# A change to a kernel

A Trainium2 kernel in Tile. Each change is traced through the code before it is run; then its result is given, and at the end why.

## The inputs

From the reference program:

~~~python
D_MODEL = 1024
BATCH = 1
SEQ = 512
DEPTH = 1
N_HEADS = 8
HEAD_DIM = 64
V_DIM = 2 * HEAD_DIM
ROPE_THETA = 10000.0
Q_BLOCK = 128
SSM_GROUP = 16
SSM_GROUPS = 32
SSM_WIDTH = SSM_GROUP * SSM_GROUPS
SSM_STATE = 64
DT_MIN = 0.001
DT_MAX = 0.1
D_FF = 2816
CONV_WIDTH = 3
EPS = 1e-6
QK_COLS = N_HEADS * 2 * HEAD_DIM
V_COLS = N_HEADS * V_DIM
GATE_COLS = 2 * D_MODEL
IN_COLS = 2 * QK_COLS + V_COLS + SSM_WIDTH + GATE_COLS
DEPTH_2 = 4
N_MIXERS = 4
N_CONV_LAYERS = (DEPTH_2 + 3) // 4
N_HGRN_LAYERS = (DEPTH_2 + 2) // 4
N_MLSTM_LAYERS = (DEPTH_2 + 1) // 4
N_SB_LAYERS = DEPTH_2 // 4
FFN_CONV = 3
CONV_WIDTH_2 = 31
HGRN_EXPAND = 128
HGRN_HEADS = D_MODEL // HGRN_EXPAND
HGRN_FDIM = HGRN_HEADS * HGRN_EXPAND
HGRN_VDIM = D_MODEL // HGRN_HEADS
HGRN_CHUNK = 32
MLSTM_INNER = 2 * D_MODEL
MLSTM_HEADS = 4
MLSTM_HDIM = MLSTM_INNER // MLSTM_HEADS
MLSTM_CONV = 4
MLSTM_QKV_BLOCK = 4
MLSTM_CHUNK = 64
SB_HEADS = 16
SB_HDIM = D_MODEL // SB_HEADS
SB_BLOCK = 128
def setup_inputs(seed=0):
    out = dict(first_inputs(seed))
    for name, value in second_inputs(seed + 1).items():
        if name != "x":
            out[name + "_2"] = value
    return out
def setup_inputs(seed=0):
    import zlib
    import numpy as np
    out = dict(_drawn_inputs(seed))
    spreads = {}
    factors = {'norm1_gain': 2.815,
     'q_norm_gain': 4.584,
     'k_norm_gain': 5.821,
     'lambda_q1': 32.119,
     'lambda_k2': 2.94,
     'subln_gain': 5.109,
     'ssm_a_re': 64.0,
     'ssm_a_im': 33.424,
     'ssm_log_dt': 200.0,
     'ssm_b_re': 47.256,
     'ssm_b_im': 47.584,
     'ssm_c_re': 47.488,
     'ssm_c_im': 47.208,
     'b_glu': 8.0,
     'norm2_gain': 3.805,
     'conv_b': 3.812,
     'ffn_conv_b_2': 6.234,
     'cc_b_pw1_2': 61.062,
     'cc_dw_b_2': 29.696,
     'cc_ln_g_2': 22.457,
     'cc_ln_b_2': 52.91,
     'cc_b_pw2_2': 12.086,
     'hg_lb_logits_2': 8.0,
     'hg_norm_g_2': 8.0,
     'ml_conv_b_2': 8.0,
     'ml_w_gates_2': 6.153,
     'ml_norm_g_2': 7.46,
     'ml_skip_2': 8.0}
    for name, (base, spread) in spreads.items():
        noise = np.random.default_rng([zlib.crc32(name.encode()), seed]).standard_normal(out[name].shape)
        drawn = base * np.exp(spread * noise) if base else spread * noise
        out[name] = jnp.asarray(drawn.astype(out[name].dtype))
    for name, factor in factors.items():
        out[name] = (out[name] * factor).astype(out[name].dtype)
    return out
~~~

## The kernel

This version passes the check below. Parts that the changes do not touch are left out, as marked.

~~~python
import math
from contextlib import ExitStack
from itertools import islice
import concourse.bass as bass
import concourse.tile as tile
import numpy as np
from concourse import mybir
F32 = mybir.dt.float32
F32R = mybir.dt.float32r
U8 = mybir.dt.uint8
AF = mybir.ActivationFunctionType
ALU = mybir.AluOpType
AX = mybir.AxisListType.X
PSUM = bass.MemoryType.PSUM
P = 128
T = 512
D = 1024
FF = 2816
# ... lines 19 to 21 left out
NEG = -1e30
NW = 4
NS = 47
NMIX = 10
HOLDS = (0, 0), (0, 0), (0, 8)
ZSILU = 4
ZEARLY = 20
POOLK = (3, 6)
SIG = 5
CONVS = ((8, 9),) * 5 + ((12, 6),) * 3
GSTEPS = (6, 2, 2, 6)
RSTEPS = (4, 6, 6)
FULL = ((0, 512),)
HALF = ((0, 256), (256, 256))
def const_arrays():
    p = np.arange(P)
    cols = {}
    cols["ident"] = np.eye(P)
    cols["s32"] = (p[:, None] % 32 == np.arange(32)[None, :])
    cols["quad"] = (p[:, None] // 4 == np.arange(32)[None, :])
    cols["mask_ts"] = np.where(p[None, :] > p[:, None], NEG, 0.0)
    cols["mask_st"] = np.where(p[:, None] > p[None, :], NEG, 0.0)
    cols["mask_sst"] = np.where(p[:, None] >= p[None, :], NEG, 0.0)
# ... lines 45 to 51 stand in the diff
        fold[4 + m, 1, :, m] = fold[12 + m, 1, :, m] = 1.0
    cols["fold"] = fold.reshape(P, 256)
    j, i, u = np.meshgrid(p // 32, np.arange(4), np.arange(4), indexing="ij")
    cols["span"] = (1.0 * ((i > j) & (u > j) & (u < i)) - 1.0 * ((i == j) & (u == j))).reshape(P, 16)
    inv = (1.0 / (10000.0 ** (np.arange(0, 64, 2, dtype=np.float32) / np.float32(64)))).astype(np.float32)
    ang = (np.arange(T, dtype=np.float32)[:, None] * inv[None, :]).astype(np.float32)
    c = np.cos(ang.astype(np.float64)).reshape(4, P, 32).transpose(1, 0, 2)
    s = np.sin(ang.astype(np.float64)).reshape(4, P, 32).transpose(1, 0, 2)
    cols["cos"] = c.reshape(P, 128)
    cols["sin"] = s.reshape(P, 128)
    off, where, parts = 0, {}, []
    for n, a in cols.items():
        a = np.asarray(a, np.float32)
        where[n] = (off, a.shape[1])
        off += a.shape[1]
        parts.append(a)
    return np.ascontiguousarray(np.concatenate(parts, 1)), where
class Ring:
    def __init__(self, tiles):
        self.t, self.i = tiles, 0
    def __call__(self):
        t = self.t[self.i % len(self.t)]
        self.i += 1
        return t
class Kern:
    def __init__(self, ctx, tc, a, consts, where):
# ... lines 78 to 84 left out
        self.banks = [psum.tile([P, T], F32, name=f"bank{i}") for i in range(8)]
        self.set_banks(mm=(0, 1, 2, 3), ax=(4, 5, 6, 7))
        keep = lambda n, dt=F32, w=T: self.const.tile([P, w], dt, name=n)
        many = lambda n, c, dt=F32, w=T: Ring([keep(f"{n}{i}", dt, w) for i in range(c)])
        self.raw = many("raw", 2, F32, 2048)
        self.wh, self.wl = many("wh", NW, F32R, 1024), many("wl", NW, F32R, 1024)
        self.rings = {"hf": many("hf", 6), "sq": many("sq", 2), "mix": many("mix", NMIX)}
        for n in ("vs", "qs", "m2", "var", "y0", "nb"):
            self.rings[n] = many(n, 1)
        self.rings["M"], self.rings["lnc"] = many("M", 2, F32, 48), many("lnc", 2, F32, 32)
        self.invx, self.matr = keep("invx", F32, P), keep("matr", F32R, 256)
        self.rings["edge"] = many("edge", 4, F32, 4)
        self.rings["st"] = many("st", 6, F32, 48)
        self.rings["vrow"] = many("vrow", 1)
        self.rings["cld"] = many("cld", 1, F32, 256)
        self.rings["R"] = many("R", 1, F32, 192)
        self.rings["vl"], self.rings["vm"] = many("vl", 2, F32, 256), many("vm", 2, F32, 296)
        mix = self.rings["mix"].t
        self.rings["ffn"], self.rings["am"], self.rings["acc"] = Ring(mix[:6]), Ring(mix[6:9]), Ring(mix[9:])
        self.temps = Ring(self.rings["mix"].t + self.rings["hf"].t)
        self.consts, self.where = consts, where
        n_p = sum(where[k][1] for k in ("ident", "s32", "quad"))
# ... lines 107 to 109 left out
        self.ident = self.c["ident"]
# ... lines 111 to 119 left out
    def set_banks(self, **names):
        self.bank = {k: Ring([self.banks[i] for i in v]) for k, v in names.items()}
    def cload(self, *names):
        o = self.where[names[0]][0]
        n = sum(self.where[k][1] for k in names)
        t = self.rings["cld"]()[:, 0:n]
        self.nc.sync.dma_start(out=t, in_=self.consts[:, o:o + n])
        return t
    def masks(self):
        if self.maskr is not None:
            return
        self.maskr = self.const.tile([P, 3, P], F32R, name="maskr")
        for i, m in enumerate(("mask_ts", "mask_st", "mask_sst")):
            self.nc.gpsimd.tensor_copy(out=self.maskr[:, i, :], in_=self.cload(m))
        self.identr = self.const.tile([P, P], F32R, name="identr")
        self.nc.gpsimd.tensor_copy(out=self.identr, in_=self.ident)
    def slot(self, name, dt=F32):
        return self.sp.tile([P, T], dt, tag="s", bufs=NS, name=name)
    def tmp(self, name="mix"):
        return self.rings[name]()
# ... lines 140 to 147 left out
    def col(self, shape, name, dt=F32):
        self.uid += 1
        n = int(np.prod(shape[1:]))
# ... lines 151 to 158 left out
    def psm(self):
        return self.bank["mm"]()
    def psa(self):
        return self.bank["ax"]()
    def vecs(self, aps, ring="vm"):
        nc = self.nc
        total = sum(ap.shape[0] for ap in aps)
        V = self.tmp(ring)[:, 0:total]
# ... lines 167 to 176 left out
        for b in range(0, total, T):
            n = min(T, total - b)
            rows = self.tmp("vrow").rearrange("p (a f) -> p a f", f=P)
            if n % P:
                nc.gpsimd.memset(rows[:, n // P, :], 0.0)
            for o, m, ap in todo:
                if b <= o < b + T:
                    o2 = o - b
                    nc.sync.dma_start(out=rows[o2 % P:o2 % P + m, o2 // P, :], in_=ap)
            ps = self.psa()
            for t in range((n + P - 1) // P):
                nc.tensor.transpose(out=ps[:, t * P:(t + 1) * P], in_=rows[:, t, :], identity=self.ident)
            nc.scalar.copy(out=V[:, b:b + n], in_=ps[:, :n])
        return outs
    def wload(self, w, k0, kt, c0, ncol, tok, eng):
# ... lines 192 to 194 left out
        nc.sync.dma_start(out=rv, in_=w[k0 * P:(k0 + kt) * P, c0:c0 + ncol].rearrange("(k p) n -> p k n", p=P))
        res = []
        n = ncol if tok else P if kt > 4 else 2 * P
        for i in range(kt // 4 if tok else ncol // n):
            src = rv[:, 4 * i:4 * i + 4, :] if tok else rv[:, :, i * n:(i + 1) * n]
            h, l = (t[:, :src.shape[1] * n].rearrange("p (k n) -> p k n", n=n) for t in (self.wh(), self.wl()))
            nc.scalar.copy(out=h, in_=src)
            eng.tensor_tensor(out=l, in0=src, in1=h, op=ALU.subtract)
            res += [(h, l)] if tok else [(h[:, :, c:c + P], l[:, :, c:c + P]) for c in range(0, n, P)]
        return res
    def split(self, src, hi, lo, eng="act"):
        nc = self.nc
        if eng == "act":
            nc.scalar.copy(out=hi, in_=src)
        else:
            nc.vector.tensor_copy(out=hi, in_=src)
        nc.vector.tensor_tensor(out=lo, in0=src, in1=hi, op=ALU.subtract)
    def mm3(self, out, wh, wl, xh, xl, start, stop):
        mm = self.nc.tensor.matmul
        i = mm(out=out, lhsT=wh, rhs=xh, start=start, stop=False)
        if self.mark is not None:
            self.after(i, self.mark)
        mm(out=out, lhsT=wl, rhs=xh, start=False, stop=False)
        return mm(out=out, lhsT=wh, rhs=xl, start=False, stop=stop)
    def wblock(self, w, kts, c0, ncol=256, tok=False, eng=None):
        res, k0 = [], 0
        for kt in kts:
            res.append((k0, kt, self.wload(w, k0, kt, c0, ncol, tok, eng or self.nc.vector)))
            k0 += kt
        return res
    def feat(self, blk, j, xh, xl, parts=FULL):
        n = sum(b[1] for b in blk)
        res = []
        for o, w in parts:
            ps = self.psm()[:, 0:w]
            c = slice(o, o + w)
            for k0, kt, tiles in blk:
                wh, wl = tiles[j]
                for k in range(kt):
                    self.mm3(ps, wh[:, k, :], wl[:, k, :], xh[k0 + k][:, c], xl[k0 + k][:, c],
# ... lines 235 to 237 left out
    def tok(self, blk, xh, xl):
        _, kt, tiles = blk[0]
        mm = self.nc.tensor.matmul
        for half in range(2):
            ps = self.psm().rearrange("p (t n) -> p t n", n=256)
            for t in range(2):
                tt = slice((2 * half + t) * P, (2 * half + t + 1) * P)
# ... lines 245 to 251 left out
        ps = self.psm()
        for k0, kt, tiles in blk:
# ... lines 254 to 260 left out
    def tok_steps(self, blk, xh, xl, use):
        _, kt, tiles = blk[0]
        mm = self.nc.tensor.matmul
        for half in range(2):
            ps = self.psm().rearrange("p (t n) -> p t n", n=256)
            for t in range(2):
                tt = slice((2 * half + t) * P, (2 * half + t + 1) * P)
# ... lines 268 to 276 left out
    def act(self, dst, parts, func=AF.Copy, **kw):
        for ps, o, w in parts:
# ... lines 279 to 286 left out
        mm = nc.tensor.matmul
# ... lines 288 to 331 left out
    def ln_scale(self, o, w, X, pool=POOLK):
# ... lines 333 to 335 left out
        m2, var = (self.tmp(n)[:, o:o + w] for n in ("m2", "var"))
        nc.scalar.activation(out=m2, in_=pm, func=AF.Square)
        def sub(k):
# ... lines 339 to 405 left out
    def load_back(self, tiles=range(8)):
# ... lines 407 to 409 left out
    def load_x(self, src, between=None):
# ... lines 411 to 413 left out
        for o, w in HALF:
# ... lines 415 to 424 left out
            for k in range(8):
                ps = self.psa()
                for t in range(2):
                    nc.tensor.transpose(out=ps[:, t * P:(t + 1) * P], in_=xt[t][k // 4][:, k % 4 * P:(k % 4 + 1) * P],
                                        identity=self.ident)
# ... lines 430 to 433 left out
    def store_x(self, dst):
        nc = self.nc
        for t in range(4):
            for h in range(2):
                ps = self.psa()
                for k in range(4):
                    nc.tensor.transpose(out=ps[:, k * P:(k + 1) * P], in_=self.X[h * 4 + k][:, t * P:(t + 1) * P],
                                        identity=self.ident)
# ... lines 442 to 447 left out
    def finish(self, dst, g, b):
        nc = self.nc
        mix = self.rings["mix"].t
        G, B = mix[6:8], mix[8:10]
        for rows, v in ((G, g), (B, b)):
# ... lines 453 to 456 left out
        xs, sums = {}, self.col([P, 4, 2, 2], "sums")
        def out(t, h):
            ps = self.psa()
            for k in range(4):
                nc.tensor.transpose(out=ps[:, k * P:(k + 1) * P], in_=self.X[h * 4 + k][:, t * P:(t + 1) * P],
                                    identity=self.ident)
# ... lines 463 to 469 left out
            m, m2, var, y, z = st[:, 0:2], st[:, 2:3], st[:, 3:4], st[:, 4:5], st[:, 5:6]
# ... lines 471 to 482 left out
    def silu_c(self, c_row):
        v, = self.vecs([c_row])
        self.cs = self.col([P, 8], "cs")
        nc, cs = self.nc, self.cs
# ... lines 487 to 490 left out
        self.exps.append(nc.scalar.activation(out=cs, in_=cs, func=AF.Exp))
        nc.vector.tensor_tensor(out=cs, in0=cs, in1=v, op=ALU.mult)
    def adaln(self, w, brow):
        nc = self.nc
        R = self.tmp("R")
        for blk in range(12):
# ... lines 497 to 503 left out
            tr = self.tmp("am")
# ... lines 505 to 508 left out
        ps = self.psa()
        Rv = R.rearrange("p (j r) -> p r j", r=4)
        for r in range(4):
            nc.tensor.matmul(out=ps[32 * r:32 * r + 32, :48], lhsT=self.c["s32"], rhs=Rv[:, r, :], start=True,
                             stop=True)
# ... lines 514 to 532 left out
        for ps, o, w in parts:
# ... lines 534 to 557 left out
    def conv_taps(self, part, w, b, j, width, dst, edge=None):
        nc = self.nc
        ps, o, n = part
        n1 = width - 1
        col = lambda s: w[:, n1 - s, j:j + 1]
        self.act(dst, [part], AF.Identity, scale=col(0), bias=b[:, j:j + 1])
# ... lines 564 to 572 left out
    def ffn(self, w_up, cw, cb, w_down, gate, stats=True, steps=None, emit=None, out=None):
        nc = self.nc
        hid = {}
        def up(jb):
            bg = self.wblock(w_up, [8], jb * 256)
            bv = self.wblock(w_up, [8], FF + jb * 256)
            halves = jb == 0
            dst = [self.tmp("ffn") for _ in range(4)]
# ... lines 581 to 598 left out
        def dn(k0, k1, last):
            xh, xl = ([hid[k][i] for k in range(k0, k1)] for i in range(2))
            wd = w_down[k0 * P:k1 * P, :]
            for nb in range(4):
                blk = self.wblock(wd, [k1 - k0], nb * 256)
                if last and nb == 2 and (stats or out is not None):
                    b2 = self.wblock(wd, [k1 - k0], 768)
                    if out is not None:
                        def use(i, part):
                            self.add_res(4 + i, [part], gate)
                            if i == 3:
                                for t in range(part[1] // P, (part[1] + part[2]) // P):
# ... lines 611 to 615 left out
                for jj in range(2):
                    n = nb * 2 + jj
                    self.add_res(n, self.feat(blk, jj, xh, xl), gate)
                    if last:
                        if emit is not None:
                            emit(n)
                        if out is not None and n == 3:
# ... lines 623 to 636 left out
        if steps is not None:
# ... lines 638 to 640 left out
    def proj_res(self, w, xh, xl, gate, mean=True, early=False):
        self.stats_begin(mean=mean)
        for n0 in (0, 4):
            b0, b1 = (self.wblock(w, [8], (n0 + i) * P) for i in (0, 2))
            tiles = [(b, jj) for b in (b0, b1) for jj in range(2)]
            if n0:
                self.down4(tiles, xh, xl, gate)
                break
            ts = [self.stat_tile(self.X[i]) for i in range(4)]
            def use(i, part):
                self.add_res(i, [part], gate)
                self.stat(*ts[i], part[1:])
            self.feats(tiles, xh, xl, use, early)
def weave(*gens):
    n = max(c for _, c in gens)
    done = [0] * len(gens)
    for i in range(n):
        for x, (g, c) in enumerate(gens):
# ... lines 659 to 661 left out
    for g, _ in gens:
        for _ in g:
            pass
def rope_tables(K, gain, name, scale):
# ... lines 666 to 668 left out
    AB = K.slot("AB" + name).rearrange("p (a t i) -> p a t i", a=2, i=64)
    A, B = AB[:, 0], AB[:, 1]
    cs = K.cload("cos", "sin").rearrange("p (a t i) -> p a t i", a=2, i=32)
    cos, sin = cs[:, 0], cs[:, 1]
    nc.gpsimd.tensor_scalar(out=g, in0=g, scalar1=scale, scalar2=None, op0=ALU.mult)
    lo, hi = slice(0, 32), slice(32, 64)
    bc = lambda x: x.unsqueeze(1).to_broadcast([P, 4, 32])
    nc.gpsimd.tensor_tensor(out=A[:, :, lo], in0=cos, in1=bc(g[:, lo]), op=ALU.mult)
    nc.gpsimd.tensor_tensor(out=A[:, :, hi], in0=cos, in1=bc(g[:, hi]), op=ALU.mult)
    nc.gpsimd.tensor_tensor(out=B[:, :, hi], in0=sin, in1=bc(g[:, lo]), op=ALU.mult)
    nc.gpsimd.tensor_scalar(out=g[:, hi], in0=g[:, hi], scalar1=-1.0, scalar2=None, op0=ALU.mult)
    nc.gpsimd.tensor_tensor(out=B[:, :, lo], in0=sin, in1=bc(g[:, hi]), op=ALU.mult)
    return A, B
def qk_heads(K, blk, tabs, name, out):
    nc = K.nc
    A, B = tabs
    rot = []
    for half, ps in enumerate(K.tok(blk, K.Hh, K.Hl)):
        q, m1, m2 = K.tmp("pair"), K.tmp("rot"), K.tmp("pair")
        flat = ps.rearrange("p t n -> p (t n)")
        nc.scalar.activation(out=m2, in_=flat, func=AF.Square)
        nc.scalar.copy(out=q, in_=flat)
        st = K.tmp("st")
        ms, y, z = st[:, 0:8], st[:, 8:16], st[:, 16:24]
        nc.vector.tensor_reduce(out=ms, in_=m2.rearrange("p (a i) -> p a i", i=64), axis=AX, op=ALU.add)
# ... lines 694 to 696 left out
        nc.vector.tensor_tensor(out=q3, in0=q3, in1=rs.unsqueeze(2).to_broadcast([P, 8, 64]), op=ALU.mult)
        q4, m14, m24 = (x.rearrange("p (t c i) -> p t c i", t=2, i=64) for x in (q, m1, m2))
        tt = slice(2 * half, 2 * half + 2)
        lo, hi = slice(0, 32), slice(32, 64)
        for dst, src, tab in ((m24[:, :, :, lo], q4[:, :, :, hi], B[:, tt, lo]),
                              (m24[:, :, :, hi], q4[:, :, :, lo], B[:, tt, hi])):
            nc.gpsimd.tensor_tensor(out=dst, in0=src, in1=tab.unsqueeze(2).to_broadcast([P, 2, 4, 32]), op=ALU.mult)
        nc.vector.tensor_tensor(out=m14, in0=q4, in1=A[:, tt, :].unsqueeze(2).to_broadcast([P, 2, 4, 64]),
                                op=ALU.mult)
        nc.vector.tensor_tensor(out=m1, in0=m1, in1=m2, op=ALU.add)
        rot.append(m1)
        yield
    for hh in range(2):
        pT = K.psm()
        for t in range(4):
            r = rot[t // 2][:, (t % 2) * 256 + hh * P:(t % 2) * 256 + (hh + 1) * P]
            nc.tensor.transpose(out=pT[:, t * P:(t + 1) * P], in_=r, identity=K.ident)
        x = K.slot(name + "T")
        nc.scalar.copy(out=x, in_=pT)
        out.append(x)
    yield
def lam_cols(K):
    nc, a = K.nc, K.a
    t = K.col([P, 4, 64], "lam")
    for i, n in enumerate(("lambda_q1", "lambda_k1", "lambda_q2", "lambda_k2")):
# ... lines 722 to 728 left out
    nc.vector.tensor_tensor(out=n, in0=s[:, 1:2], in1=s[:, 0:1], op=ALU.subtract)
    nc.vector.tensor_scalar(out=n, in0=n, scalar1=-0.2, scalar2=None, op0=ALU.add)
    return n
def diff_head(K, q, k, v, nlam, gcol, inv, dst):
    nc = K.nc
    mm = nc.tensor.matmul
    po = K.bank["po"]()
    for t in range(4):
        n = (t + 1) * P
        tt = slice(t * P, n)
        st = K.tmp("st")
        nm, sm = st[:, 0:2], st[:, 2:4]
        if t < 2:
            ps, pr = K.psa(), K.tmp("head")
            ps, pr = [ps[:, 0:n], ps[:, n:2 * n]], [pr[:, 0:n], pr[:, n:2 * n]]
        else:
            ps, pr = [K.psa()[:, 0:n] for _ in range(2)], [K.tmp("head")[:, 0:n] for _ in range(2)]
        for c in range(2):
            r = slice(c * 64, c * 64 + 64)
            mm(out=ps[c], lhsT=q[r, tt], rhs=k[r, :n], start=True, stop=False)
            mm(out=ps[c][:, tt], lhsT=K.identr, rhs=K.maskr[:, 0, :], start=False, stop=True)
            nc.vector.tensor_reduce(out=nm[:, c:c + 1], in_=ps[c], axis=AX, op=ALU.max, negate=True)
            nc.scalar.activation(out=pr[c], in_=ps[c], func=AF.Exp, bias=nm[:, c:c + 1],
# ... lines 752 to 754 left out
        nc.scalar.activation(out=pr[0], in_=pr[0], func=AF.Copy, scale=sm[:, 0:1])
        nc.vector.scalar_tensor_tensor(out=pr[0], in0=pr[1], scalar=sm[:, 1:2], in1=pr[0], op0=ALU.mult, op1=ALU.add)
        pT = K.psa()
        for s in range(t + 1):
            nc.tensor.transpose(out=pT[:, s * P:(s + 1) * P], in_=pr[0][:, s * P:(s + 1) * P], identity=K.ident)
        aT = K.tmp("head")
        nc.scalar.copy(out=aT[:, :n], in_=pT[:, :n])
        for s in range(t + 1):
            mm(out=po[:, tt], lhsT=v[:, s, :], rhs=aT[:, s * P:(s + 1) * P], start=s == 0, stop=s == t)
        if t < 3:
            yield
    sq = K.rings["sq"].t[1]
    nc.scalar.activation(out=sq, in_=po, func=AF.Square)
    pm = K.psa()
    mm(out=pm, lhsT=inv, rhs=sq, start=True, stop=True)
    var = K.tmp("var")
    nc.vector.tensor_scalar(out=var, in0=pm, scalar1=RMS_EPS, scalar2=None, op0=ALU.add)
    rs = K.rsqrt2(var, log=True)
    o = K.tmp("out") if dst is not None else K.rings["mix"].t[9]
    nc.vector.scalar_tensor_tensor(out=o, in0=po, scalar=gcol, in1=rs, op0=ALU.mult, op1=ALU.mult)
    if dst is not None:
        nc.sync.dma_start(out=dst, in_=o)
    yield
class SSM:
    def __init__(self, K, are, aim):
        nc, a = K.nc, K.a
        self.K = K
        small = Ring([K.tmp(n) for n in ("hf", "hf", "hf", "hf", "hf", "hf", "vs", "qs", "m2")])
        dtr = K.col([16, 2], "dtr")
        nc.sync.dma_start(out=dtr, in_=a["ssm_log_dt"][0].rearrange("(i g) -> i g", g=2))
        rows = small()[:16, 0:P]
        nc.gpsimd.tensor_copy(out=rows.rearrange("p (g s) -> p g s", g=2),
                              in_=dtr.unsqueeze(2).to_broadcast([16, 2, 64]))
        ps = K.psa()
        nc.tensor.transpose(out=ps[:, 0:16], in_=rows, identity=K.ident[:16, :16])
        dt = K.col([P, 16], "dt")
# ... lines 791 to 797 stand in the diff
        tt(ang[:, 0, :], aim, dt, ALU.mult)
        for w in range(1, 9):
            nc.gpsimd.tensor_scalar(out=ang[:, w, :], in0=ang[:, 0, :], scalar1=float(2 ** w), scalar2=None,
                                    op0=ALU.mult)
        n = small()[:, 0:144].rearrange("p (w i) -> p w i", i=16)
        big = 1.5 * 2.0 ** 23
        nc.gpsimd.tensor_scalar(out=n, in0=ang, scalar1=1.0 / (2 * math.pi), scalar2=None, op0=ALU.mult)
        nc.gpsimd.tensor_scalar(out=n, in0=n, scalar1=big, scalar2=None, op0=ALU.add)
        nc.gpsimd.tensor_scalar(out=n, in0=n, scalar1=big, scalar2=None, op0=ALU.subtract)
        c1 = 6.28125
        c2 = float(np.float32(np.round((2 * math.pi - c1) * 2 ** 20) / 2 ** 20))
        c3 = 2 * math.pi - c1 - c2
        for c in (c1, c2, c3):
# ... lines 811 to 827 stand in the diff
        nc.vector.reciprocal(out=den, in_=den)
        tt(cr, nr, are, ALU.mult)
        tt(x, ni, aim, ALU.mult)
        tt(cr, cr, x, ALU.add)
        tt(cr, cr, den, ALU.mult)
        tt(ci, ni, are, ALU.mult)
        tt(x, nr, aim, ALU.mult)
        tt(ci, ci, x, ALU.subtract)
        tt(ci, ci, den, ALU.mult)
        b = []
        for nm in ("ssm_b_re", "ssm_b_im"):
            t = small()[:, 0:256].rearrange("p (i c) -> p i c", c=16)
# ... lines 840 to 939 stand in the diff
    r1 = lambda n: a[n][0].rearrange("(r f) -> r f", f=P)
    r2 = lambda n: a[n][0].rearrange("k (r f) -> (k r) f", f=P)
    n1, are, aim = K.vecs([r1("norm1_gain"), a["ssm_a_re"][0].rearrange("(i g) s -> i (g s)", g=2),
                           a["ssm_a_im"][0].rearrange("(i g) s -> i (g s)", g=2)], ring="vl")
    w_in = a["w_in"][0]
    K.logexp(n1[:, 0:1], n1[:, 1:2])
    blk = []
    K.load_x(a["x"][0], lambda: blk.append(K.wblock(w_in, [8], 3072, eng=nc.gpsimd)))
    n2, sub, bglu, dcol, cw, cb = K.vecs([
        r1("norm2_gain"), r1("subln_gain"), r1("b_glu"), a["ssm_d"][0].rearrange("(q g) c -> q (g c)", q=4),
        r2("conv_w"), r1("conv_b")])
    for c, s in ((n1, -0.5), (n2, -0.5), (sub, -0.4)):
        nc.vector.tensor_scalar(out=c, in0=c, scalar1=s, scalar2=None, op0=ALU.mult)
    nbg = K.col([P, 4], "nbglu")
    nc.vector.tensor_scalar(out=nbg, in0=bglu, scalar1=-1.0, scalar2=None, op0=ALU.mult)
    K.rms_apply(n1, log=True)
    K.spill()
    mix = K.rings["mix"].t
    K.rings["rot"], K.rings["pair"] = Ring(mix[:2]), Ring(mix[2:5])
    K.rings["head"], K.rings["out"] = Ring(mix[5:8] + [K.slot("head")]), Ring([mix[8]] + [K.slot("out") for _ in range(2)])
    K.rings["glu"] = Ring(K.rings["hf"].t)
    u = []
    blk.append(K.wblock(w_in, [8], 3328, eng=nc.gpsimd))
# ... lines 963 to 969 left out
    def pair(p, q, k, v):
# ... lines 971 to 974 left out
        bv = K.wblock(w_in, [8], 2 * D + p * 256, tok=True)
        vt = K.slot("v0"), K.slot("v1")
        for half, ps in enumerate(K.tok(bv, K.Hh, K.Hl)):
            for jj in range(2):
                d = vt[jj].rearrange("p (t e) -> p t e", e=P)
                nc.scalar.copy(out=d[:, 2 * half:2 * half + 2, :], in_=ps[:, :, jj * P:(jj + 1) * P])
            yield
        v.extend(x.rearrange("p (t e) -> p t e", e=P) for x in vt)
    def heads(q, k, v):
        for hh in range(2):
            n = len(od)
            od.append(K.dram.tile([P, T], F32, name=f"od{n}") if n < 7 else None)
            yield from diff_head(K, q[hh], k[hh], v[hh], nlam, sub, inv, od[n])
    def gates():
        for n in range(8):
            blk = K.wblock(w_in, [8], 3584 + n % 2 * D + n // 2 * 256, eng=nc.gpsimd if n >= 5 else None)
            for jj in range(2):
                t = K.tmp("out")
                K.act(t, K.feat(blk, jj, K.Hh, K.Hl))
                gd.append(K.dram.tile([P, T], F32, name=f"gd{len(gd)}"))
                nc.sync.dma_start(out=gd[-1], in_=t)
                yield
    def recurrence():
        for q in range(4):
            yield from ssm.run(q, u, dcol)
    def logistic(x):
        e = K.tmp("glu")
        nc.scalar.activation(out=e, in_=x, func=AF.Abs)
        nc.scalar.activation(out=e, in_=e, func=AF.Exp, scale=-1.0)
        nc.scalar.activation(out=e, in_=e, func=AF.Ln, bias=1.0)
        nc.vector.scalar_tensor_tensor(out=x, in0=x, scalar=0.0, in1=e, op0=ALU.max, op1=ALU.add)
        K.exps.append(nc.scalar.activation(out=x, in_=x, func=AF.Exp, scale=-1.0))
    def sigmoids():
        for n in range(SIG):
# ... lines 1009 to 1011 left out
            nc.scalar.activation(out=e, in_=e, func=AF.Exp, scale=-1.0)
            nc.scalar.activation(out=e, in_=e, func=AF.Ln, bias=1.0)
            nc.vector.scalar_tensor_tensor(out=t, in0=t, scalar=0.0, in1=e, op0=ALU.min, op1=ALU.subtract)
            K.exps.append(nc.scalar.activation(out=t, in_=t, func=AF.Exp))
            yield
    def glu():
# ... lines 1018 to 1029 left out
        for nb in range(2):
            blk = K.wblock(a["w_glu"][0], [4], nb * 256)
            for jj in range(2):
                q = nb * 2 + jj
                s = K.tmp("glu")
                K.act(s, K.feat(blk, jj, gh, gl), AF.Identity, scale=-1.0, bias=nbg[:, q:q + 1])
# ... lines 1036 to 1045 left out
    for _ in pair(0, *st):
        pass
    K.masks()
    K.set_banks(mm=(0, 1, 2), y=(3,), po=(4,), ax=(5, 6, 7))
    K.logexp(u[3][:, 0:1], ssm.sw[:, 0, 0:1])
# ... lines 1051 to 1062 left out
    K.set_banks(mm=(0, 1, 2, 3), ax=(4, 5, 6, 7))
    K.rings["back"] = Ring(K.rings["hf"].t)
    def back(src):
        t = K.tmp("back")
        nc.sync.dma_start(out=t, in_=src)
        return t
    ts, oh, ol, ch, cl = ([] for _ in range(5))
    sg = lambda t: K.after(nc.scalar.activation(out=t, in_=t, func=AF.Sigmoid), *K.exps[-12:])
    for nb in range(4):
        blk = K.wblock(a["w_ssm_proj"][0], [4], nb * 256)
        for jj in range(2):
            ts.append(mix[len(ts)])
            t = ts[-1]
            if len(ts) > SIG:
                t = back(gd[4 * nb + 2 + jj])
                sg(t)
# ... lines 1079 to 1084 left out
    for nb in range(4):
        blk = K.wblock(a["w_attn_proj"][0], [8], nb * 256)
        for jj in range(2):
            t = back(gd[4 * nb + jj])
            sg(t)
# ... lines 1090 to 1097 left out
    K.ffn(a["w_up"][0], cw.rearrange("p (t j) -> p t j", j=44), cb, a["w_down"][0], None, stats=False, steps=steps,
          emit=emit)
def conformer(K, w1, b1, dw, dwb, lg, lb, w2, gate):
    nc = K.nc
    mm = nc.tensor.matmul
# ... lines 1103 to 1106 left out
    nc.vector.tensor_tensor(out=wl, in0=dw, in1=wh, op=ALU.subtract)
    dv, dhv, dlv = (x.rearrange("p (t j) -> p t j", j=8) for x in (dw, wh.bitcast(F32), wl))
# ... lines 1109 to 1112 left out
    def conv(j, u, parts, npe, npool):
        spe, spool = range(2, 2 * npe + 2, 2), range(31 - 2 * npool, 31, 2)
        sdve = [s for s in range(1, 31) if s not in spe and s not in spool]
        col = lambda s, v=dv: v[:, 30 - s, j:j + 1]
        dh, dl = [], []
        for i, s in enumerate(spe):
            if i % 4 == 0:
                n = min(4, npe - i)
                k0 = 32 - s - 2 * n
# ... lines 1122 to 1155 left out
    for jb in range(4):
        bg = K.wblock(w1, [8], D + jb * 256)
        ba = K.wblock(w1, [8], jb * 256)
        sg, us = [rsg() for _ in range(2)], [ru() for _ in range(2)]
# ... lines 1160 to 1168 left out
        K.feats([(b, jj) for jj in range(2) for b in (bg, ba)], K.Hh, K.Hl, use, jb in (0, 3))
# ... lines 1170 to 1185 left out
    K.proj_res(w2, yh, yl, gate, early=True)
def hgrn2(K, w_in, lbl, norm_g, w_out, gate):
# ... lines 1188 to 1220 left out
    def dense(hp, raw):
# ... lines 1222 to 1232 left out
        bv = K.wblock(w_in, [8], 2 * D + hp * 256, tok=True)
# ... lines 1234 to 1257 left out
    def core(h, q, f, g, v):
# ... lines 1259 to 1263 left out
        bc = ch(b)
# ... lines 1265 to 1284 left out
        A = Am[h % 2]
# ... lines 1286 to 1297 left out
        ps = K.psa()
# ... lines 1299 to 1302 left out
        nc.scalar.copy(out=A[0:64, :].rearrange("p (n c i) -> p n c i", c=2, i=64)[:, :, 1, :],
                       in_=ps[0:64, 0:256].rearrange("p (n i) -> p n i", i=64))
# ... lines 1305 to 1311 left out
        nc.scalar.copy(out=kT[:, 0:384], in_=pt[:, 0:384])
# ... lines 1313 to 1316 left out
        S = qq
# ... lines 1318 to 1327 left out
        sq, on = kk, kd
# ... lines 1329 to 1343 left out
    K.set_banks(mm=(0, 1, 2), ax=(3, 4, 5, 6, 7))
    cur = []
    for _ in dense(0, cur):
# ... lines 1347 to 1355 left out
    K.set_banks(mm=(0, 1, 2, 3), ax=(4, 5, 6, 7))
    K.load_back()
    K.proj_res(w_out, oh, ol, gate)
def mlstm(K, w_up, cw, cb, w4, wg, bg, ng, skip, w_down, gate):
# ... lines 1360 to 1366 left out
    def setup():
# ... lines 1368 to 1371 left out
        for x in range(3):
            t = K.temp()
            src = wg[x * 2048:(x + 1) * 2048, :].rearrange("(j g o) m -> g j (o m)", g=32, o=4)
# ... lines 1375 to 1393 left out
    def bd(dst, src):
# ... lines 1395 to 1402 left out
    K.set_banks(mm=(0, 1, 2, 3), ax=(4, 5, 6))
# ... lines 1404 to 1406 left out
    for jb in range(0, 8, 2):
        tiles = [(blk, jj) for blk in (K.wblock(w_up, [8], (jb + i) * 256) for i in range(2)) for jj in range(2)]
# ... lines 1409 to 1416 left out
        for j in range(jb * 2, jb * 2 + 4):
# ... lines 1418 to 1429 left out
            pv = K.psa()
# ... lines 1431 to 1436 left out
    K.set_banks(mm=(0, 1, 2, 3), ax=(4, 5, 6))
# ... lines 1438 to 1461 left out
    for _ in range(ZEARLY):
        next(zs)
    K.logexp((cur["z"] if ZSILU else x)[:, 0:1], x[:, 0:1])
    nc.scalar.copy(out=graw[:16, :], in_=pgate[:16, :])
# ... lines 1466 to 1504 left out
    mm = nc.tensor.matmul
# ... lines 1506 to 1511 left out
    def core(h, out):
# ... lines 1513 to 1524 left out
        S = [K.psa() for _ in range(4)]
# ... lines 1526 to 1561 left out
        mm(out=pmb, lhsT=K.ident[0:4, h:h + 1].to_broadcast([4, P]), rhs=m[0:4, :], start=True, stop=True)
        den, fl = K.tmp("var"), K.tmp("nb")
# ... lines 1564 to 1570 left out
        K.stats_begin(4, mat=inv)
# ... lines 1572 to 1621 left out
        K.set_banks(mm=(0, 1, 2, 3), ax=(4, 5, 6, 7))
# ... lines 1623 to 1629 left out
    K.set_banks(mm=(0, 1), pq=(2, 3), ax=(4, 5, 6, 7))
# ... lines 1631 to 1637 left out
        K.mark = nxt["S"]
        for _ in islice(p, a):
            pass
        K.mark = None
        for _ in c:
            pass
        K.mark = nxt["mm"]
        for _ in p:
            pass
        K.mark = None
        cur = nxt
    for _ in post(3, cur):
        pass
def stick(K, w_qkv, w_out, gate):
    nc = K.nc
    mm = nc.tensor.matmul
# ... lines 1654 to 1657 left out
    V = {}
# ... lines 1659 to 1661 left out
    def dense(i, out):
        pb, jj = i // 2, i % 2
        if jj == 0:
            V[pb] = [[rv().rearrange("p (t e) -> p t e", e=P) for _ in range(2)] for _ in range(2)]
            bv = K.wblock(w_qkv, [8], 2 * D + pb * 256, tok=True)
# ... lines 1667 to 1718 left out
        nc.scalar.copy(out=x[0:64, :], in_=po[0:64, :])
# ... lines 1720 to 1725 left out
    def split_o(t, new=lambda: K.slot("o", F32R)):
# ... lines 1727 to 1731 left out
        K.order(nc.sync.dma_start(out=t, in_=od[i]))
# ... lines 1733 to 1739 left out
        for k0, k1 in ((0, 2), (2, 6)):
# ... lines 1741 to 1745 left out
    K.set_banks(mm=(0, 1, 2), po=(3,), ax=(4, 5, 6, 7))
# ... lines 1747 to 1749 left out
    for _ in dense(0, cur):
# ... lines 1751 to 1763 left out
    K.set_banks(mm=(0, 1), po=(2, 3), ax=(4, 5, 6, 7))
# ... lines 1765 to 1771 left out
    K.set_banks(mm=(0, 1, 2, 3), ax=(4, 5, 6, 7))
# ... lines 1773 to 1775 left out
    K.stats_begin(vadd=nc.vector)
# ... lines 1777 to 1790 left out
        ps = K.psa()
# ... lines 1792 to 1799 left out
        ps = K.psm()[:, 0:n1]
        part4(n, ps, slice(o1, o1 + n1), range(8))
        done(n, (ps, o1, n1))
def second_block(K, first=0, last=3, src=None, dst=None):
    nc, a = K.nc, K.a
    def rows(name, *idx):
# ... lines 1806 to 1816 left out
    def cols(i, which):
# ... lines 1818 to 1851 left out
        for _ in steps:
# ... lines 1853 to 1857 left out
    for i in range(first, last + 1):
# ... lines 1859 to 1865 left out
        elif i == 2:
            cw, cb, ng, sk = K.vecs([rows("ml_conv_w_2", 0), rows("ml_conv_b_2"), rows("ml_norm_g_2"),
# ... lines 1868 to 1875 left out
        cw = V[i][3].rearrange("p (t j) -> p t j", j=44)
# ... lines 1877 to 1884 left out
    second_block(K, src=lambda steps, emit: first_block(K, steps, emit), dst=out[0])
# ... lines 1886 to 1904 left out
~~~

## The check

Each version is built for the chip and then run in the instruction-level simulator with its race detector on. The run must end, and the outputs must be finite and agree with the reference within bounds. A version can fail by a data race, a semaphore race, a deadlock, NaN or inf, wrong values, a read of memory that it has not written, or a refusal by the build. The simulator fills memory that was never written with NaN and refuses most reads of bytes that still belong to an earlier tile. Tile gives a tile its slot at its first write; tiles of one tag take their slots in the order in which the code first writes them, while other ready work may be reordered; a deadlock over slots is found when the kernel is built.

## Change 1, to the kernel above

~~~diff
--- before.py
+++ after.py
@@ -45,7 +45,6 @@
     cols["ntri"] = -1.0 * (p[:, None] >= p[None, :])
     cols["chunk"] = (p[:, None] <= p[None, :]) & (p[:, None] // 32 == p[None, :] // 32)
     cols["next"] = (p[:, None] // 32 + 1 == p[None, :] // 32) & (p[:, None] // 64 == p[None, :] // 64)
-    cols["half"] = ((p[:, None] // 16) % 2 == np.arange(P)[None, :] // 64)
     fold = np.zeros((P, 2, 4, 32))
     for m in range(4):
         fold[m, 0, :, m] = fold[8 + m, 0, :, m] = 1.0
@@ -791,7 +790,7 @@
         nc.scalar.activation(out=dt, in_=ps[:, 0:16], func=AF.Exp)
         tt = lambda o, x, y, op: nc.gpsimd.tensor_tensor(out=o, in0=x, in1=y, op=op)
         new = lambda n: K.col([P, 16], n)
-        mag = self.mag = new("mag")
+        mag = new("mag")
         tt(mag, are, dt, ALU.mult)
         nc.scalar.activation(out=mag, in_=mag, func=AF.Exp)
         ang = small()[:, 0:144].rearrange("p (w i) -> p w i", i=16)
@@ -811,17 +810,34 @@
             nc.vector.scalar_tensor_tensor(out=ang, in0=n, scalar=-c, in1=ang, op0=ALU.mult, op1=ALU.add)
         lim = 3.1415925
         nc.gpsimd.tensor_scalar(out=ang, in0=ang, scalar1=lim, scalar2=-lim, op0=ALU.min, op1=ALU.max)
-        tr = K.slot("trig")[:, 0:432].rearrange("p (a w i) -> p a w i", a=3, i=16)
-        self.cw, self.sw, self.nsw = tr[:, 0], tr[:, 1], tr[:, 2]
+        tr = K.slot("trig")
+        tv = tr[:, 0:288].rearrange("p (a w i) -> p a w i", a=2, i=16)
+        self.cw, self.sw = tv[:, 0], tv[:, 1]
         nc.scalar.activation(out=self.sw, in_=ang, func=AF.Sin)
         nc.scalar.activation(out=self.cw, in_=ang, func=AF.Sin, scale=0.5)
         tt(self.cw, self.cw, self.cw, ALU.mult)
         nc.gpsimd.tensor_scalar(out=self.cw, in0=self.cw, scalar1=-2.0, scalar2=1.0, op0=ALU.mult, op1=ALU.add)
-        nc.gpsimd.tensor_scalar(out=self.nsw, in0=self.sw, scalar1=-1.0, scalar2=None, op0=ALU.mult)
-        nr, ni, den, x, cr, ci = (new(m) for m in ("nr", "ni", "den", "x", "cr", "ci"))
-        tt(nr, mag, self.cw[:, 0, :], ALU.mult)
-        nc.gpsimd.tensor_scalar(out=nr, in0=nr, scalar1=-1.0, scalar2=None, op0=ALU.add)
-        tt(ni, mag, self.sw[:, 0, :], ALU.mult)
+        lam = tr[:, 288:448].rearrange("p (x k i) -> p x k i", x=2, i=16)
+        lr, li = self.lr, self.li = lam[:, 0], lam[:, 1]
+        nc.gpsimd.memset(lr[:, 0, :], 1.0)
+        nc.gpsimd.memset(li[:, 0, :], 0.0)
+        mk = mag
+        for w, k in enumerate((1, 2, 4)):
+            if w:
+                m2 = new(f"mag{k}")
+                tt(m2, mk, mk, ALU.mult)
+                mk = m2
+            tt(lr[:, k, :], mk, self.cw[:, w, :], ALU.mult)
+            tt(li[:, k, :], mk, self.sw[:, w, :], ALU.mult)
+        self.mag4 = mk
+        x = new("x")
+        for o, u0, u1, op in ((lr, lr, li, ALU.subtract), (li, li, lr, ALU.add)):
+            tt(x, u1[:, 2, :], li[:, 1, :], ALU.mult)
+            tt(o[:, 3, :], u0[:, 2, :], lr[:, 1, :], ALU.mult)
+            tt(o[:, 3, :], o[:, 3, :], x, op)
+        nr, den, cr, ci = (new(m) for m in ("nr", "den", "cr", "ci"))
+        ni = li[:, 1, :]
+        nc.gpsimd.tensor_scalar(out=nr, in0=lr[:, 1, :], scalar1=-1.0, scalar2=None, op0=ALU.add)
         tt(den, are, are, ALU.mult)
         tt(x, aim, aim, ALU.mult)
         tt(den, den, x, ALU.add)
@@ -840,100 +856,136 @@
             nc.sync.dma_start(out=t, in_=a[nm][0].rearrange("(i g) s c -> (g s) i c", g=2))
             b.append(t)
         bc = lambda v: v.unsqueeze(2).to_broadcast([P, 16, 16])
-        self.bb = []
         tmp = small()[:, 0:256].rearrange("p (i c) -> p i c", c=16)
-        for x0, x1, op in ((b[0], b[1], ALU.subtract), (b[1], b[0], ALU.add)):
-            bd = small()
-            nc.gpsimd.memset(bd, 0.0)
-            bv = bd.rearrange("p (i g c) -> p i g c", g=2, c=16)
-            r = small()[:, 0:256].rearrange("p (i c) -> p i c", c=16)
-            tt(r, x0, bc(cr), ALU.mult)
+        self.B = K.slot("ssmB").rearrange("p (x i c) -> p x i c", x=2, c=16)
+        for x, (x0, x1, op) in enumerate(((b[0], b[1], ALU.subtract), (b[1], b[0], ALU.add))):
+            tt(self.B[:, x], x0, bc(cr), ALU.mult)
             tt(tmp, x1, bc(ci), ALU.mult)
-            for g in range(2):
-                s = slice(64 * g, 64 * g + 64)
-                tt(bv[s, :, g, :], r[s], tmp[s], op)
-            ps = K.psa()
-            for q in range(4):
-                nc.tensor.transpose(out=ps[:, q * P:(q + 1) * P], in_=bd[:, q * P:(q + 1) * P], identity=K.ident)
-            self.bb.append(K.slot("bb"))
-            nc.scalar.copy(out=self.bb[-1], in_=ps)
-        self.cm = []
-        hm = K.cload("half")
-        for nm, sg in (("ssm_c_re", 1.0), ("ssm_c_im", -1.0)):
+            tt(self.B[:, x], self.B[:, x], tmp, op)
+        self.C = K.slot("ssmC").rearrange("p (x i c) -> p x i c", x=2, c=16)
+        for x, (nm, sg) in enumerate((("ssm_c_re", 1.0), ("ssm_c_im", -1.0))):
             rows = small().rearrange("p (q g s) -> p q g s", q=4, g=2)
             for g in range(2):
                 nc.sync.dma_start(out=rows[:, :, g, :], in_=a[nm][0].rearrange("(q j) c s -> (j c) q s", q=4))
-            half = hm.rearrange("p (g s) -> p g s", g=2).unsqueeze(1).to_broadcast([P, 4, 2, 64])
-            tt(rows, rows, half, ALU.mult)
             ps = K.psa()
             for q in range(4):
                 nc.tensor.transpose(out=ps[:, q * P:(q + 1) * P], in_=rows[:, q].rearrange("p g s -> p (g s)"),
                                     identity=K.ident)
-            t = K.slot("cm")
-            nc.scalar.activation(out=t, in_=ps, func=AF.Copy, scale=sg)
-            self.cm.append(t)
+            pv = ps.rearrange("p (i g c) -> p i g c", g=2, c=16)
+            for g in range(2):
+                s = slice(64 * g, 64 * g + 64)
+                nc.scalar.activation(out=self.C[s, x], in_=pv[s, :, g, :], func=AF.Copy, scale=sg)
         C = self.c32 = K.slot("c32").rearrange("p (i w) -> p i w", w=32)
         S = self.s32 = K.slot("s32").rearrange("p (i w) -> p i w", w=32)
-        f = small.t + [K.tmp("vrow"), K.rings["sq"].t[0]] + [K.slot("sw") for _ in range(2)]
-        self.tab = [[*f[2 * i:2 * i + 2], f[4][:, 256 * i:256 * i + 256]] for i in range(2)]
-        self.work = [f[5:9], f[9:13]]
         nc.gpsimd.memset(C[:, :, 0:1], 1.0)
         nc.gpsimd.memset(S[:, :, 0:1], 0.0)
         tmp = small()[:, 0:256].rearrange("p (i w) -> p i w", w=16)
         for lev in range(5):
-            w = 2 ** lev
-            cw, sw = (v[:, lev, :].unsqueeze(2).to_broadcast([P, 16, w]) for v in (self.cw, self.sw))
-            A, B = C[:, :, 0:w], S[:, :, 0:w]
-            for dst, u0, u1, op in ((C, A, B, ALU.subtract), (S, B, A, ALU.add)):
-                o = dst[:, :, w:2 * w]
-                tt(tmp[:, :, 0:w], u1, sw, ALU.mult)
-                tt(o, u0, cw, ALU.mult)
-                tt(o, o, tmp[:, :, 0:w], op)
-    def tables(self, i):
-        K = self.K
-        g = K.nc.gpsimd
-        C, S, tmp = self.tab[i % 2]
-        g.tensor_copy(out=C[:, 0:32], in_=self.c32[:, i, :])
-        g.tensor_copy(out=S[:, 0:32], in_=self.s32[:, i, :])
-        for lev in range(5, 9):
-            w = 2 ** lev
-            c, s, ns = (v[:, lev, i:i + 1] for v in (self.cw, self.sw, self.nsw))
-            for dst, u0, u1, k in ((C, C, S, ns), (S, S, C, s)):
-                o = dst[:, w:2 * w]
-                K.nc.scalar.activation(out=tmp[:, 0:w], in_=u1[:, 0:w], func=AF.Copy, scale=k)
-                K.nc.scalar.activation(out=o, in_=u0[:, 0:w], func=AF.Copy, scale=c)
-                g.tensor_tensor(out=o, in0=o, in1=tmp[:, 0:w], op=ALU.add)
-        return C, S
+            self.double(C, S, slice(0, 16), lev, tmp)
+        f = small.t + [K.tmp("vrow"), K.rings["sq"].t[0]]
+        self.work, self.cs, self.rho, self.tmp = f[0:4], f[4:6], f[6], f[7]
+        self.taps, self.bb = f[8], f[9:11]
+        self.bd, self.cd = ([K.slot(n) for _ in range(2)] for n in ("bd", "cd"))
+        self.c0 = K.slot("c0")
+        for t in (*self.bd, *self.cd, self.c0, self.taps, self.rho):
+            nc.gpsimd.memset(t, 0.0)
+    def double(self, C, S, tiles, lev, tmp):
+        tt = lambda o, x, y, op: self.K.nc.gpsimd.tensor_tensor(out=o, in0=x, in1=y, op=op)
+        w, n = 2 ** lev, tiles.stop - tiles.start
+        cw, sw = (v[:, lev + 2, tiles].unsqueeze(2).to_broadcast([P, n, w]) for v in (self.cw, self.sw))
+        A, B = C[:, :, 0:w], S[:, :, 0:w]
+        for dst, u0, u1, op in ((C, A, B, ALU.subtract), (S, B, A, ALU.add)):
+            o = dst[:, :, w:2 * w]
+            tt(tmp[:, :, 0:w], u1, sw, ALU.mult)
+            tt(o, u0, cw, ALU.mult)
+            tt(o, o, tmp[:, :, 0:w], op)
+    def tables(self, q):
+        tiles = slice(4 * q, 4 * q + 4)
+        C, S = (x.rearrange("p (j n) -> p j n", n=P) for x in self.cs)
+        for o, x in ((C, self.c32), (S, self.s32)):
+            self.K.nc.scalar.copy(out=o[:, :, 0:32], in_=x[:, tiles, :])
+        tmp = self.tmp[:, 0:256].rearrange("p (j n) -> p j n", n=64)
+        for lev in (5, 6):
+            self.double(C, S, tiles, lev, tmp)
+    def powers(self, src, q, k0, conj, dst):
+        tt = lambda o, x, y, op: self.K.nc.gpsimd.tensor_tensor(out=o, in0=x, in1=y, op=op)
+        t0, t1 = (self.tmp[:, o:o + 256].rearrange("p (k j c) -> p k j c", k=4, c=16) for o in (0, 256))
+        re, im = (src[:, x, 4 * q:4 * q + 4].unsqueeze(1).to_broadcast([P, 4, 4, 16]) for x in range(2))
+        lr, li = (v[:, k0:k0 + 4, 4 * q:4 * q + 4].unsqueeze(3).to_broadcast([P, 4, 4, 16])
+                  for v in (self.lr, self.li))
+        sub, add = (ALU.add, ALU.subtract) if conj else (ALU.subtract, ALU.add)
+        for d, x0, x1, op in ((dst[0], re, im, sub), (dst[1], im, re, add)):
+            dv = d.rearrange("p (k j g c) -> p k j g c", k=4, g=2, c=16)
+            tt(t0, x0, lr, ALU.mult)
+            tt(t1, x1, li, ALU.mult)
+            for g in range(2):
+                s = slice(64 * g, 64 * g + 64)
+                tt(dv[s, :, :, g, :], t0[s], t1[s], op)
+    def prepare(self, q):
+        K, nc = self.K, self.K.nc
+        self.tables(q)
+        self.powers(self.B, q, 0, False, self.bd)
+        for x in range(2):
+            ps = K.psa()
+            for k in range(4):
+                nc.tensor.transpose(out=ps[:, k * P:(k + 1) * P], in_=self.bd[x][:, k * P:(k + 1) * P], identity=K.ident)
+            nc.scalar.copy(out=self.bb[x], in_=ps)
+        self.powers(self.C, q, 1, True, self.cd)
+        c0 = self.c0[:, 0:256].rearrange("p (x j g c) -> p x j g c", x=2, g=2, c=16)
+        for g in range(2):
+            s = slice(64 * g, 64 * g + 64)
+            nc.gpsimd.tensor_copy(out=c0[s, :, :, g, :], in_=self.C[s, :, 4 * q:4 * q + 4])
+        nc.scalar.copy(out=self.rho.rearrange("p (j n) -> p j n", n=P)[:, :, 1:P],
+                       in_=self.mag4[:, 4 * q:4 * q + 4].unsqueeze(2).to_broadcast([P, 4, P - 1]))
     def run(self, q, u, dcol):
         K, nc = self.K, self.K.nc
-        v, g = nc.vector, nc.gpsimd
+        v = nc.vector
         mm = nc.tensor.matmul
+        self.prepare(q)
+        yield
+        ub = u[q].rearrange("p (n k) -> p k n", k=4)
+        part = [slice(32 * j, 32 * j + 32) for j in range(4)]
+        bank = [K.psm(), K.psm()]
+        for x, pb in enumerate(bank):
+            for j, r in enumerate(part):
+                for k in range(4):
+                    mm(out=pb[:, j * P:(j + 1) * P], lhsT=self.bb[x][r, k * P:(k + 1) * P], rhs=ub[r, 3 - k, :],
+                       start=k == 0, stop=k == 3)
+        t, (C, S) = self.work, self.cs
+        br, bi = bank
+        for o, x0, x1 in ((t[0], br, C), (t[1], bi, S), (t[2], bi, C), (t[3], br, S)):
+            v.tensor_tensor(out=o, in0=x0, in1=x1, op=ALU.mult)
+        v.tensor_tensor(out=t[0], in0=t[0], in1=t[1], op=ALU.add)
+        v.tensor_tensor(out=t[2], in0=t[2], in1=t[3], op=ALU.subtract)
+        yield
+        for o, x in ((t[1], t[0]), (t[3], t[2])):
+            v.tensor_tensor_scan(out=o, data0=self.rho, data1=x, initial=0.0, op0=ALU.mult, op1=ALU.add)
+        for o, x0, x1 in ((t[0], C, t[1]), (t[1], S, t[1]), (t[2], C, t[3]), (t[3], S, t[3])):
+            v.tensor_tensor(out=o, in0=x0, in1=x1, op=ALU.mult)
+        v.tensor_tensor(out=t[0], in0=t[0], in1=t[3], op=ALU.subtract)
+        v.tensor_tensor(out=t[2], in0=t[2], in1=t[1], op=ALU.add)
+        ps = K.psa()
+        c0 = self.c0[:, 0:256].rearrange("p (x c) -> p x c", x=2)
+        for j, r in enumerate(part):
+            for x in range(2):
+                w = dict(lhsT=self.bd[x][:, r], tile_position=(0, 32 * j))
+                cd = self.cd[x].rearrange("p (k c) -> p k c", c=P)[:, 0:3, r]
+                mm(out=ps[r, 0:32], rhs=c0[:, x, r], start=x == 0, stop=x == 1, **w)
+                mm(out=ps[r, 32:P].rearrange("p (k c) -> p k c", c=32), rhs=cd, start=x == 0, stop=x == 1, **w)
+            nc.scalar.copy(out=self.taps.rearrange("p (k c) -> p k c", c=P)[r, :, r],
+                           in_=ps[r, 0:P].rearrange("p (k c) -> p k c", c=32))
+        yield
         y = K.bank["y"]()
-        for j in range(4):
-            i = 4 * q + j
-            C, S = self.tables(i)
-            r = slice(32 * j, 32 * j + 32)
-            br, bi = K.psm(), K.psm()
-            for x, pb in enumerate((br, bi)):
-                mm(out=pb, lhsT=self.bb[x][r, q * P:(q + 1) * P], rhs=u[q][r, :], start=True, stop=True)
-            t = self.work[i % 2]
-            for o, x0, x1 in ((t[0], br, C), (t[1], bi, S), (t[2], bi, C), (t[3], br, S)):
-                v.tensor_tensor(out=o, in0=x0, in1=x1, op=ALU.mult)
-            g.tensor_tensor(out=t[0], in0=t[0], in1=t[1], op=ALU.add)
-            g.tensor_tensor(out=t[2], in0=t[2], in1=t[3], op=ALU.subtract)
-            rho = self.mag[:, i:i + 1].to_broadcast([P, T])
-            for o, x in ((t[1], t[0]), (t[3], t[2])):
-                v.tensor_tensor_scan(out=o, data0=rho, data1=x, initial=0.0, op0=ALU.mult, op1=ALU.add)
-            for e, o, x0, x1 in ((v, t[0], C, t[1]), (v, t[1], S, t[1]), (v, t[2], C, t[3]), (g, t[3], S, t[3])):
-                e.tensor_tensor(out=o, in0=x0, in1=x1, op=ALU.mult)
-            g.tensor_tensor(out=t[0], in0=t[0], in1=t[3], op=ALU.subtract)
-            g.tensor_tensor(out=t[2], in0=t[2], in1=t[1], op=ALU.add)
-            for x, s in ((0, t[0]), (1, t[2])):
-                mm(out=y[r, :], lhsT=self.cm[x][:, q * P + 32 * j:q * P + 32 * j + 32], rhs=s, start=x == 0, stop=x == 1,
-                   tile_position=(0, 32 * j))
-            if j < 3:
-                yield
-        v.scalar_tensor_tensor(out=u[q], in0=u[q], scalar=dcol[:, q:q + 1], in1=y, op0=ALU.mult, op1=ALU.add)
+        yv = y.rearrange("p (k n) -> p k n", n=P)
+        for k in range(4):
+            mm(out=yv[:, k:4, :], lhsT=self.taps[:, k * P:(k + 1) * P], rhs=ub[:, 0:4 - k, :], start=k == 0, stop=False)
+        for j, r in enumerate(part):
+            for k in range(4):
+                for x, s in ((0, t[0]), (1, t[2])):
+                    mm(out=yv[r, k, 1:P], lhsT=self.cd[x][:, k * P + 32 * j:k * P + 32 * j + 32],
+                       rhs=s[:, j * P:(j + 1) * P - 1], start=False, stop=x == 1 and k == 3 and j == 3,
+                       tile_position=(0, 32 * j))
+        v.scalar_tensor_tensor(out=ub, in0=ub, scalar=dcol[:, q:q + 1], in1=yv, op0=ALU.mult, op1=ALU.add)
         yield
 def first_block(K, steps=None, emit=None):
     nc, a = K.nc, K.a
~~~

### Trace

1. Hunks in order.
   - Constants: the `half` column is dropped.
   - `mag` becomes local.
   - `trig` slot: `nsw` goes; `lr`, `li` are added at columns 288:448. `mag4` is a column tile of its own.
   - Setup: `self.B`, `self.C` replace the block-diagonal `bb` and `cm`. `c32`/`s32` are built through `double`. The scratch list is repartitioned. Besides those of `self.B` and `self.C`, new slots are `bd`x2, `cd`x2 and `c0`.
   - `tables`, `powers` and `prepare` work per q instead of per tile.
   - `run`: four time steps per block, two `psm` banks for all j, one `psa` bank for `taps`, one `y` bank.

2. Does any printed reader of `half`, `nsw`, `mag`, `cm` remain? The only reads were `K.cload("half")`, `self.nsw` in the old `tables`, `self.mag` in the old `run`, and `self.cm`; all are deleted. `ssm.sw[:, 0, 0:1]` in `K.logexp` still exists as `tv[:, 1]`. The names close.

3. Shapes of the powers. 448 - 288 = 160 = 2 x 5 x 16, so `lr` and `li` have k = 0..4. k=0 comes from the memsets, k = 1, 2, 4 from the loop with w = 0, 1, 2 (angles 1, 2, 4 times), and k=3 from the `u0`/`u1` loop: real = lr2·lr1 - li2·li1, imaginary = li2·lr1 + lr2·li1. `powers(self.B, q, 0, ...)` reads 0..3 and `powers(self.C, q, 1, ...)` reads 1..4; every entry is written. `ang` has w = 0..8, and `double` reads `lev + 2`, at most 8. In bounds.

4. Scratch list: nine tiles in `small.t` plus `vrow` and `sq.t[0]` give 11. `work` 0-3, `cs` 4-5, `rho` 6, `tmp` 7, `taps` 8, `bb` 9-10. The tile last returned by `small()` for the doubling `tmp` may later be one of these, but the memsets of `taps` and `rho` follow it in code, and Tile orders a write after the earlier accesses. `bd`, `cd`, `c0` are cleared before partial writes, and `dv[s, :, :, g, :]` with `s` = 64g..64g+63 always fills the same half-blocks, so zeros persist for q = 1..3.

5. Slots: old SSM holders were trig, two bb, two cm, c32, s32 and two sw, which is 9. The new ones are trig, ssmB, ssmC, c32, s32, two bd, two cd and c0, which is 10, one more under `NS = 47`. The other live slots are partly in omitted lines, so the total cannot be formed from the page and no deadlock is asserted.

6. Engine legality: the pool operations in `powers` use SBUF only, with three free dims (4, 4, 16). PSUM reads go through `nc.scalar` and `nc.vector`. The vector multiplies have one PSUM input each (`br` with `C`). `tensor_scan` has SBUF inputs, all starting at partition 0. Legal.

7. Recurrence values. `ub[r, 3 - k, :]` with lam^k B gives the state increment over times 4n..4n+3. `rho` column 0 of each 128 stays 0 from the memset because the copy writes 1:P, so the scan over 512 restarts at each j. The output uses C·lam^(k+1) with state n-1, via `yv[r, k, 1:P]` and `s[:, j*P:(j+1)*P - 1]`. `conj` with the stored -c_im gives cre·lr - cim·li. The algebra holds.

8. Input matmuls: `pb[:, j*P:(j+1)*P]`, start at k=0. For j=0, four matmuls finish before j=1 starts. The start of j=1 clears the bank's bits but j=0 is complete and its data stays. Values close. The row tiles are a different matter: j=0 uses rows 0-31 and j=1 rows 32-63, writing the same bank back to back over all quadrants. The Trainium skill's PSUM page says two TensorE writes from different row tiles into one bank and quadrant can collide, and that software must separate them. The old body took a new `K.psm()` bank of the ring `(0, 1, 2)` for each `j` and `x`. This is a real hazard on silicon; whether the race detector reports two writes of one engine's queue is not shown.

9. The y bank: the k=0 matmul with `start=True` writes `yv[:, 0:4, :]`, 512 columns and 128 partitions, setting every bit. k=1..3 and all 32 state matmuls use `start=False` and add. No second start reaches this bank. By that count no sum is lost.

10. The taps bank, with j=0 and r = 0:32. Issue order on TensorE:
   - x=0: `mm(out=ps[r, 0:32], ..., start=True)` clears bank bits in quadrant 0, writes G0 = B_re·C_re, and sets bits 0:32.
   - x=0: `mm(out=ps[r, 32:P]..., start=True)` targets the same bank and the same quadrant.
   - x=1: `ps[r, 0:32]` with start false.
   - x=1: `ps[r, 32:P]` with start false.
   
   Does the second start spare columns 0:32? The Trainium skill's PSUM page says that a start clears the bits, not data, over the whole 2 KiB bank for the written quadrants, and that two open groups there cannot both use it. So bits 0:32 are clear when the x=1 matmul arrives, and it overwrites G0 with only the imaginary product. Columns 32:128 were set by the second start, so they accumulate correctly.

11. A middle trip, j=2 (r = 64:96): the starts hit quadrant 2 only, so j=0 and j=1 are not disturbed, but the same loss repeats inside quadrant 2. Last trip j=3: the same. Every q repeats all four. TensorE writes land in program order, so no schedule avoids it. Could the two groups sit in different banks? Both outputs are views of one `ps = K.psa()`, so no.

12. Effect: `nc.scalar.copy(out=self.taps...[r, :, r], in_=ps[r, 0:P]...)` copies columns 0:32 into tap k=0, and that tap multiplies the current input in `yv[:, 0:4, :]` through `ub[:, 0:4, :]`. The zero-lag tap should be Re(C·B), with both products; it holds only the second. By that rule all 512 time steps and all 512 channels of the SSM receive a direct term that lacks the real product. Nothing downstream rebuilds it: `ub` takes `yv` plus the dcol term.

13. Ranking. The lost real product is certain on every schedule and likely gives wrong outputs. The row-tile sharing in step 8 comes earlier in the PE stream but depends on detection not shown. The extra slot in step 5 is undecided. The forecast is a run that ends, with values off the reference through the zero-lag tap.

Verdict before the run: it gives wrong values (chance of passing: 10 in 100).

### Result

The version failed with a data race.

~~~text
PsumBankConflict: PSUM bank conflict (core 0): PE WRITE(bank1_67) and the earlier PE WRITE(bank1_67) both use PSUM bank 1, partitions 0-31, and nothing orders them: the earlier instruction is PE instruction #682 and engine PE is only synchronized with PE instructions through #638. PSUM collision: two Tensor Engine matmuls from different row tiles (stationary operands at SBUF partitions 0 and 32, tiling mode 32x128) write the same PSUM bank quadrant (partitions 0-127 and 0-127) without ordering. The PE array runs different row tiles of one tiling mode concurrently; on trn2 this is NRT error 1004 (PSUM_COLLISION) at 4 or more fp32 columns per matmul and silently wrong sums at 1-2 columns.
Prior Instruction I-1385 :  PE Matmult out=[dt.float32@bank1_67_set:[[512, 128], [1, 128]]] in=[dt.float32@u_371_set:[[512, 32], [4, 128]], dt.float32@vrow0_124_set+384:[[512, 32], [1, 128]]] start_tensor_calc=False stop_tensor_calc=True tile_size=(32, 128) tile_position=(0, 0) 
Current Instruction I-1386 :  PE Matmult out=[dt.float32@bank1_67_set+128:[[512, 128], [1, 128]]] in=[dt.float32@u_371_set+16387:[[512, 32], [4, 128]], dt.float32@vrow0_124_set+16384:[[512, 32], [1, 128]]] start_tensor_calc=True stop_tensor_calc=False tile_size=(32, 128) tile_position=(32, 0) 
~~~

## Why change 1 failed

Another version passed the same check. Against the failing version (the hunks that bear on the fault; one other is left out):

~~~diff
--- before.py
+++ after.py
@@ -945,20 +945,22 @@
         yield
         ub = u[q].rearrange("p (n k) -> p k n", k=4)
         part = [slice(32 * j, 32 * j + 32) for j in range(4)]
-        bank = [K.psm(), K.psm()]
-        for x, pb in enumerate(bank):
-            for j, r in enumerate(part):
+        t, (C, S) = self.work, self.cs
+        for j, r in enumerate(part):
+            c = slice(j * P, (j + 1) * P)
+            pb = K.psm()
+            for x in range(2):
+                o = pb[:, x * P:(x + 1) * P]
                 for k in range(4):
-                    mm(out=pb[:, j * P:(j + 1) * P], lhsT=self.bb[x][r, k * P:(k + 1) * P], rhs=ub[r, 3 - k, :],
-                       start=k == 0, stop=k == 3)
-        t, (C, S) = self.work, self.cs
-        br, bi = bank
-        for o, x0, x1 in ((t[0], br, C), (t[1], bi, S), (t[2], bi, C), (t[3], br, S)):
+                    mm(out=o, lhsT=self.bb[x][r, k * P:(k + 1) * P], rhs=ub[r, 3 - k, :], start=k == 0, stop=k == 3)
+                nc.scalar.copy(out=t[2 * x][:, c], in_=o)
+        for o, x0, x1, op, y in ((t[1], t[0], C, None, None), (t[3], t[2], S, ALU.add, t[1]),
+                                 (t[2], t[2], C, None, None), (t[0], t[0], S, ALU.subtract, t[2])):
             v.tensor_tensor(out=o, in0=x0, in1=x1, op=ALU.mult)
-        v.tensor_tensor(out=t[0], in0=t[0], in1=t[1], op=ALU.add)
-        v.tensor_tensor(out=t[2], in0=t[2], in1=t[3], op=ALU.subtract)
+            if op is not None:
+                v.tensor_tensor(out=o, in0=y, in1=o, op=op)
         yield
-        for o, x in ((t[1], t[0]), (t[3], t[2])):
+        for o, x in ((t[1], t[3]), (t[3], t[0])):
             v.tensor_tensor_scan(out=o, data0=self.rho, data1=x, initial=0.0, op0=ALU.mult, op1=ALU.add)
         for o, x0, x1 in ((t[0], C, t[1]), (t[1], S, t[1]), (t[2], C, t[3]), (t[3], S, t[3])):
             v.tensor_tensor(out=o, in0=x0, in1=x1, op=ALU.mult)
@@ -967,11 +969,11 @@
         ps = K.psa()
         c0 = self.c0[:, 0:256].rearrange("p (x c) -> p x c", x=2)
         for j, r in enumerate(part):
-            for x in range(2):
-                w = dict(lhsT=self.bd[x][:, r], tile_position=(0, 32 * j))
-                cd = self.cd[x].rearrange("p (k c) -> p k c", c=P)[:, 0:3, r]
-                mm(out=ps[r, 0:32], rhs=c0[:, x, r], start=x == 0, stop=x == 1, **w)
-                mm(out=ps[r, 32:P].rearrange("p (k c) -> p k c", c=32), rhs=cd, start=x == 0, stop=x == 1, **w)
+            cd = [x.rearrange("p (k c) -> p k c", c=P)[:, 0:3, r] for x in self.cd]
+            for o, w in ((ps[r, 0:32], [c0[:, x, r] for x in range(2)]),
+                         (ps[r, 32:P].rearrange("p (k c) -> p k c", c=32), cd)):
+                for x in range(2):
+                    mm(out=o, lhsT=self.bd[x][:, r], rhs=w[x], start=x == 0, stop=x == 1, tile_position=(0, 32 * j))
             nc.scalar.copy(out=self.taps.rearrange("p (k c) -> p k c", c=P)[r, :, r],
                            in_=ps[r, 0:P].rearrange("p (k c) -> p k c", c=32))
         yield
~~~

The input matmuls put all four `j` into one bank: `pb[:, j*P:(j+1)*P]`, with `lhsT=self.bb[x][r, ...]` and `r` starting at partition 32j. For `x=0`, I-1385 is the last matmul of `j=0` (stationary offset 384 = k 3, `tile_position=(0, 0)`). I-1386 is the first of `j=1` (column offset 128, partition 32, `tile_position=(32, 0)`). Both have tile size 32x128 and write bank 1 on all 128 partitions.

The deciding rule stands in the message and in the Trainium skill's PSUM page: different row tiles may not write one bank and quadrant at the same time, disjoint columns included, and software must order them. PE was synchronized only through #638, not #682.

The repair takes `pb = K.psm()` inside the `j` loop, so adjacent row tiles write different banks. Both `x` groups of one `j` share a row tile. With three `mm` banks, `j=3` returns to the bank of `j=0`, and its write must follow the `nc.scalar.copy` reads of that bank, which follow its matmuls. This cures the fault rather than silencing the check.

A chip would be harmed: the page gives error 1004 from 4 fp32 columns up, and these matmuls write 128.

The trace in hindsight. Step 8 found the exact pair and called it a hazard, then left it because detection "is not shown"; step 13 ranked it below the taps fault. The result shows that the check counts a PSUM bank conflict as a data race. The page says this collision is raised, not merely that it "can" occur. Step 8 also said that for `j=0` "four matmuls finish before j=1 starts". That is false: the message says that the PE array runs different row tiles of one tiling mode concurrently, so "Values close", which rested on it, had no basis. No wait separates `j=0` from `j=1`, and both precede every taps matmul. Those facts decided the result, and the forecast in step 13 of a run that ends was wrong.

In the replaced `run`, each `j` and `x` took its own `K.psm()` bank, and reuse waited on the vector reads. Step 8 noted the separate banks without drawing that conclusion.

Steps 10 and 11 hold by the zero-region rule: the second start clears the bits of columns 0:32, so `x=1` overwrites. That fault's effect is not run. The passing version lacks it, because it finishes both `x` of the first output before the second output starts.

To carry over. When matmuls are packed into one PSUM bank, list each one's stationary start partition: different row tiles of one tiling mode on the same bank and quadrant need an ordering wait, an explicit drain or separate banks, even at disjoint columns. Then check separately that no start falls between the matmuls of another open group in that bank and quadrant.
